# A change to a kernel

A Trainium2 kernel in raw Bass for eight cores. Each change is traced through the code before it is run; then its result is given, and at the end why.

## The inputs

From the reference program:

~~~python
D_MODEL = 1024
BATCH = 8
SEQ = 2048
DEPTH = 2
SG_WIDTH = D_MODEL // 2
SG_CHUNK = 128
SG_GROUPS = 4
CV_WIDTH = D_MODEL // 2
CV_KERNEL = 31
HEAD_DIM = 64
N_Q_HEADS = D_MODEL // 2 // HEAD_DIM
N_KV_HEADS = N_Q_HEADS // 4
Q_WIDTH = N_Q_HEADS * HEAD_DIM
KV_WIDTH = N_KV_HEADS * HEAD_DIM
WINDOW = 128
ROPE_THETA = 10000.0
SC_WIDTH = D_MODEL // 2
SC_KERNEL = 3
N_BRANCH = 4
BRANCH_WIDTH = D_MODEL // 2
D_FF = -(-8 * D_MODEL // (3 * 256)) * 256
EPS = 1e-6
_PROJ_WIDTHS = (2 * SG_WIDTH, 2 * CV_WIDTH, Q_WIDTH, KV_WIDTH, KV_WIDTH, 3 * SC_WIDTH, N_BRANCH * D_MODEL)
PROJ_WIDTH = sum(_PROJ_WIDTHS)
PROJ_SPLITS = tuple(sum(_PROJ_WIDTHS[:i + 1]) for i in range(len(_PROJ_WIDTHS) - 1))
kernel_name = "hybrid_gated_four_mixer_block"
def setup_inputs(seed: int = 0) -> dict:
    key = jax.random.key(seed)
    ks = jax.random.split(key, 24)
    f32 = jnp.float32
    nrm = lambda k, shape, scale: jax.random.normal(k, shape, f32) * scale
    gain = lambda k, shape: 1.0 + 0.02 * jax.random.normal(k, shape, f32)
    return {
        "x": nrm(ks[0], (BATCH, SEQ, D_MODEL), 1.0),
        "norm_mix": gain(ks[1], (DEPTH, D_MODEL)),
        "w_in": nrm(ks[2], (DEPTH, D_MODEL, PROJ_WIDTH), D_MODEL ** -0.5),
        "sg_ln_g": gain(ks[3], (DEPTH, SG_WIDTH)),
        "sg_ln_b": nrm(ks[4], (DEPTH, SG_WIDTH), 0.02),
        "sg_w": nrm(ks[5], (DEPTH, SG_GROUPS, SG_CHUNK, SG_CHUNK), SG_CHUNK ** -0.5),
        "sg_b": 1.0 + nrm(ks[6], (DEPTH, SG_GROUPS, SG_CHUNK), 0.1),
        "cv_w": nrm(ks[7], (DEPTH, CV_KERNEL, CV_WIDTH), CV_KERNEL ** -0.5),
        "cv_b": nrm(ks[8], (DEPTH, CV_WIDTH), 0.02),
        "cv_ln_g": gain(ks[9], (DEPTH, CV_WIDTH)),
        "cv_ln_b": nrm(ks[10], (DEPTH, CV_WIDTH), 0.02),
        "attn_sinks": nrm(ks[11], (DEPTH, N_Q_HEADS), 1.0),
        "sc_w": nrm(ks[12], (DEPTH, SC_KERNEL, SC_WIDTH), SC_KERNEL ** -0.5),
        "w_branch": nrm(ks[13], (DEPTH, N_BRANCH, BRANCH_WIDTH, D_MODEL), BRANCH_WIDTH ** -0.5),
        "w_out": nrm(ks[14], (DEPTH, D_MODEL, D_MODEL), 0.5 * D_MODEL ** -0.5),
        "norm_ffn": gain(ks[15], (DEPTH, D_MODEL)),
        "w_gate_up": nrm(ks[16], (DEPTH, D_MODEL, 2 * D_FF), D_MODEL ** -0.5),
        "w_down": nrm(ks[17], (DEPTH, D_FF, D_MODEL), D_FF ** -0.5),
        "norm_final": gain(ks[18], (D_MODEL,)),
    }
~~~

## The kernel

This version passes the check below. Parts that the changes do not touch are left out, as marked.

~~~python
import contextlib
import itertools
import numpy as np
import concourse.bass as bass
import concourse.mybir as mybir
from concourse.bass_utils import run_bass_kernel_spmd
F32 = mybir.dt.float32
BF16 = mybir.dt.bfloat16
AF = mybir.ActivationFunctionType
ALU = mybir.AluOpType
AX = mybir.AxisListType
D = 1024
# ... lines 13 to 168 left out
        before = self.free[i]
# ... lines 170 to 185 left out
    for H in range(NP):
# ... lines 187 to 240 left out
def _program(nc, known):
# ... lines 242 to 363 left out
    def pe_program():
# ... lines 365 to 386 left out
        def glu(H, c, b, ready=None):
# ... lines 388 to 407 left out
        def conv_pair(c, b):
            for k0 in range(0, 31, 8):
                conv(c, b, k0, min(k0 + 8, 31))
                conv(c + 1, b, k0, min(k0 + 8, 31))
                if c == 2 and b == 1 and k0 == 0:
                    channel_norm(0, 0)
# ... lines 414 to 556 left out
            pe.matmul(bank(p), lhsT=onesb, rhs=SA[b], start=True, stop=False)
            pe.wait_ge(*ev("n2_sq", H, b, 7))
            pe.matmul(bank(p), lhsT=onesb, rhs=HB[hb.at(("n2", H, b, 7))], start=False, stop=True).then_inc(*done("n2_mm", H, b))
        def up(H, f, b, ready=False):
            w = weight(H, "gu%d" % (f // 2))
            if f % 2 == 0 and b == 0:
                pe.wait_ge(*w_ev(H, "gu%d" % (f // 2)))
            o = f % 2 * 256
            g = take(("up_g", H, f, b), ("up_s", H, f, b))
            for k in range(8):
                if ready:
                    pe.wait_ge(*ev("n2_x", H, b, k))
                ins = pe.matmul(bank(g), lhsT=w[:, k * 512 + o:k * 512 + o + 128], rhs=XN[H % 2][:, k, cols(b)], start=k == 0, stop=k == 7)
            ins.then_inc(*done("up_g", H, f, b))
            p = take(("up_u", H, f, b), ("up_y", H, f, b))
            dense(bank(p), w, 512, o + 128, xr(H, b)).then_inc(*done("up_u", H, f, b))
        def down(H, j, c0, n):
            w = weight(H, "d%d" % j)
            if c0 == 0:
                pe.wait_ge(*w_ev(H, "d%d" % j))
            if j == 0:
                pe.wait_ge(*ev("up_y", H, 21, c0 // NB))
            p = bank(take(("dn", H, j, c0), ("dn_x", H, j, c0)), (n,))
            dense(p, w, 128, 0, lambda f: gT[:, f, c0:c0 + n], 22).then_inc(*done("dn_mm", H, j, c0))
        def channel_norm(H, b):
            p = take(("cl_1", H, b), ("cl_mean", H, b))
            if H == 0:
                pe.wait_ge(*ev("cv_y", 3, b))
            else:
                pe.wait_ge(*ev("conv_y", H, 3))
            dense(bank(p), onesb, 0, 0, lambda c: yC[:, c, cols(b)], 4).then_inc(*done("cl_1", H, b))
            p = take(("cl_2", H, b), ("cl_var", H, b))
            pe.wait_ge(*ev("cl_a", H, b))
            pe.matmul(bank(p), lhsT=onesb, rhs=SA[b], start=True, stop=False)
            pe.wait_ge(*ev("cl_sq", H, b, 3))
            pe.matmul(bank(p), lhsT=onesb, rhs=HB[hb.at(("cl", H, b, 3))], start=False, stop=True).then_inc(*done("cl_2", H, b))
        def norm_out(H, i, n):
            p = bank(take(("ny", H, i), ("ny_ln", H, i)), (n,))
            pe.wait_ge(*ev("yp_a" if H == 2 else "ny_a", H, i))
            pe.matmul(p, lhsT=onesb, rhs=SA[i % 2][:, 0:n], start=True, stop=False)
            pe.wait_ge(*ev("ny_sq", H, i, 7))
            pe.matmul(p, lhsT=onesb, rhs=HB[hb.at(("ny", H, i, 7))][:, 0:n], start=False, stop=True).then_inc(*done("ny_mm", H, i))
        def begin():
            pe.wait_ge(*ev("ones"))
            for k in range(8):
                norm1_part(0, k)
            pe.wait_ge(*w_ev(0, "cf0"))
            glu(0, 0, 0, 0)
            glu(0, 1, 0)
            for i, k0 in enumerate(range(0, 31, 8)):
                conv(0, 0, k0, min(k0 + 8, 31))
                if i:
                    norm1_part(1, 2 * i - 2)
                conv(1, 0, k0, min(k0 + 8, 31))
                if i:
                    norm1_part(1, 2 * i - 1)
            norm1_part(1, 6)
            norm1_part(1, 7)
            glu(0, 0, 1, 1)
            glu(0, 1, 1)
            conv_pair(0, 1)
            short(0, 0, 0)
            short(0, 0, 1)
            pe.wait_ge(*w_ev(0, "cf1"))
            glu(0, 2, 0)
            glu(0, 3, 0)
            table1(0)
            conv_pair(2, 0)
            glu(0, 2, 1)
            glu(0, 3, 1)
            conv_pair(2, 1)
        def mixers(H):
            if H:
                short(H, 0, 0)
                if H == 3:
                    norm_out(2, 0, NB)
                short(H, 0, 1)
                if H == 3:
                    norm_out(2, 1, NB)
            for b in range(2):
# ... lines 637 to 642 stand in the diff
                    query_turn(H, i - 1)
                query(H, i)
            gate_v(H, 0)
            query_turn(H, 7)
            for ti in range(1, 4):
                gate_v(H, ti)
            short(H, 1, 0)
            for ti in range(4, 8):
                gate_v(H, ti)
            short(H, 1, 1)
            short(H, 2, 0)
            for g in range(2):
                for b in range(2):
                    mix(H, g, b)
            short(H, 2, 1)
# ... lines 658 to 665 stand in the diff
            for j in range(8):
                for b in range(2):
                    for ni in range(3):
                        merge(H, j, b, ni)
                    attend(H, 2 * j + b + 1)
        def tail(H):
            last_gate(H, 0, 0)
            last_gate(H, 0, 1)
            attend(H, 17)
            last_gate(H, 1, 0)
            last_branch(H, 0, 0)
            last_branch(H, 0, 1)
            last_branch(H, 1, 0)
            merge_last(H, 1, 1)
            for j in range(2, 4):
                for b in range(2):
                    merge_last(H, j, b)
                    if H + 1 < NP and j == 3 and b == 0:
                        norm1(H + 1, 0)
            for b in range(2):
                for j in range(4, 8):
                    merge_last(H, j, b)
            for j in range(8):
                output(H, j, 0)
                if H + 1 < NP and j == 6:
                    norm1(H + 1, 1)
            for j in range(8):
                output(H, j, 1)
                if j == (5 if H + 1 < NP else 2):
                    norm2(H, 0)
            if H + 1 < NP:
                pe.wait_ge(*w_ev(H + 1, "cf0"))
                glu(H + 1, 0, 0, 0)
                glu(H + 1, 0, 1, 1)
                glu(H + 1, 1, 0)
                norm2(H, 1)
                glu(H + 1, 1, 1)
                pe.wait_ge(*w_ev(H + 1, "cf1"))
                for c in range(2, 4):
                    for b in range(2):
                        glu(H + 1, c, b)
                for f in range(22):
                    for b in range(2):
                        up(H, f, b, f == 0)
            else:
                for f in range(4):
                    up(H, f, 0, f == 0)
                    if f == 1:
                        norm2(H, 1)
                for f in range(4):
                    up(H, f, 1, f == 0)
                for f in range(4, 22):
                    for b in range(2):
                        up(H, f, b)
        def downs(H):
            for j in range(8):
                for b in range(2):
                    down(H, j, b * NB, NB)
                    if j == 4 and b == 1 and H == 1:
                        table1(1)
                    if j == 5:
                        channel_norm(H + 1, b)
        def downs_last(H):
            for j in range(4):
                for b in range(2):
                    down(H, j, b * NB, NB)
            for c0, n in _pieces(H, 4):
                for j in range(4, 8):
                    down(H, j, c0, n)
                    if c0 == NB and j in (5, 6):
                        norm_out(H, j - 5, 256)
                    if c0 > NB and j == 6:
                        norm_out(H, 2, 256)
            norm_out(H, 3, 256)
        begin()
        for H in range(NP):
            mixers(H)
            tail(H)
            if H + 1 < NP:
                downs(H)
            else:
                downs_last(H)
    def act_program():
# ... lines 749 to 797 left out
        def conv_out(c, b):
            ac.wait_ge(*ev("cv_mm", c, b))
            ac.activation(out=yC[:, c, cols(b)], in_=bank(banks.at(("cv", c, b))), func=AF.Identity,
                          bias=smalls[0][:, SM_CVB + c:SM_CVB + c + 1], scale=0.5).then_inc(*done("cv_y", c, b))
# ... lines 802 to 843 left out
        def channel_square(H, b, c):
            freed = ("cl_d", H, b, max(c, 1)) if c < 2 else (("cl_a", H, b) if c == 2 else ("cl_2", H, b))
            ac.wait_ge(*(ev("conv_y", H, c) if H else ev("cv_y", c, b)))
            s = fresh_half(("cl", H, b, c), freed)
            ac.activation(out=s, in_=yC[:, c, cols(b)], func=AF.Square).then_inc(*done("cl_sq", H, b, c))
        def channel_mean(H, b):
            ac.wait_ge(*ev("cl_1", H, b))
            m = fresh(("cl", H, b), ("cl_c", H, b, 3))
            ac.activation(out=m, in_=bank(banks.at(("cl_1", H, b))), func=AF.Identity, scale=1.0 / 512).then_inc(*done("cl_mean", H, b))
        def channel_root(H, b):
            ac.wait_ge(*ev("cl_var", H, b))
            inverse_root("cl", H, b, rs[b], rs[b], 1.0)
        def channel_out(H, b):
            tables(SILUS)
            for c in range(4):
                ac.wait_ge(*ev("cl_ct", H, b, c))
                ac.activation(out=yC[:, c, cols(b)], in_=FD[fd.at(("cl", H, b, c))], func=AF.Silu,
                              bias=sm_of(H)[:, SM_CVLB + c:SM_CVLB + c + 1],
                              scale=sm_of(H)[:, SM_CVG + c:SM_CVG + c + 1]).then_inc(*done("cl_y", H, b, c))
# ... lines 863 to 867 left out
            if e == 0:
                if t >= 4:
                    ac.wait_ge(*ev("att_t", H, t - 4))
                ac.wait_ge(*ev("att_m", H, t))
            for q in range(2):
                g = e * 2 + q
                ins = ac.activation(out=PU[t % 4][:, q, e, lo:lo + nk], in_=p[:, q, :], func=AF.Exp, bias=a[:, 4 + g:5 + g], scale=0.125,
                                    accum_out=a[:, 8 + g:9 + g])
            ins.then_inc(*done("att_x", H, t, e))
            if e == 1:
                ac.wait_ge(*ev("att_k", H, t))
                ac.activation(out=a[:, 16:20], in_=a[:, 12:16], func=AF.Exp).then_inc(*done("att_e", H, t))
        def turned(H, t):
            s0 = 2 if lone(H, t) else 0
            ac.wait_ge(*ev("att_t", H, t))
            ac.copy(out=PT[t % 4][:, s0:6, :], in_=bank(banks.at(("att_t", H, t)), (6, 128), BF16)[:, s0:6, :]).then_inc(*done("att_pt", H, t))
        def attended(H, t):
            n, hh = divmod(t, 2)
            ac.wait_ge(*ev("att_o", H, t))
            ac.copy(out=yAt[:, hh * 2:hh * 2 + 2, n * 128:(n + 1) * 128].rearrange("p g (e t) -> p e g t", e=2),
                    in_=bank(banks.at(("att_o", H, t)), (2, 2, 64))).then_inc(*done("att_y", H, t))
        def merge(H, j, b, ni):
            tables(EXPS, GELUS, SILUS)
            ac.wait_ge(*ev("mg_g", H, j, b, ni))
            s = fresh(("mg", H, j, b, ni), ("mg_m", H, j, b, ni))
            ac.activation(out=s, in_=bank(banks.at(("mg_g", H, j, b, ni))), func=AF.Tanh, scale=0.5).then_inc(*done("mg_s", H, j, b, ni))
        def merge_last(H, j, b):
            tables(EXPS, GELUS, SILUS)
            ac.wait_ge(*ev("ml_g", H, j, b))
            s = fresh(("ml", H, j, b), ("ml_m", H, j, b))
            ac.activation(out=s, in_=bank(banks.at(("ml_g", H, j, b))), func=AF.Tanh, scale=0.5).then_inc(*done("ml_s", H, j, b))
        def up(H, f, b):
            tables(SILUS)
            ac.wait_ge(*ev("up_g", H, f, b))
            s = fresh(("up", H, f, b), ("up_y", H, f, b))
            ac.activation(out=s, in_=bank(banks.at(("up_g", H, f, b))), func=AF.Silu).then_inc(*done("up_s", H, f, b))
        def ny_square(H, i, j):
            if H == 2:
                n, c0, at = NB, i * NB, i * NB
                freed = ("yp_d", H, i, max(j, 1)) if j < 6 else (("yp_a", H, i) if j == 6 else ("ny_mm", H, i))
            else:
                n, c0 = 256, i * 256
                at = c0 if i == 3 and j >= 4 else i // 2 * NB
                freed = ("ny_d", H, i, max(j, 1)) if j < 6 else (("ny_a", H, i) if j == 6 else ("ny_mm", H, i))
            ac.wait_ge(*ev("dn_x", H, j, at))
            s = fresh_half(("ny", H, i, j), freed)[:, 0:n]
            ac.activation(out=s, in_=xcur[:, j, c0:c0 + n], func=AF.Square).then_inc(*done("ny_sq", H, i, j))
        def ny_root(H, i):
            n = NB if H == 2 else 256
            r = rs[i] if H == 2 else rs[i // 2][:, i % 2 * 256:i % 2 * 256 + 256]
            ac.wait_ge(*ev("ny_mm", H, i))
            inverse_root("ny", H, i, r, bank(banks.at(("ny", H, i)), (n,)), 1.0 / D)
        def begin():
            ac.wait_ge(*ev("ones"))
            for k in range(8):
                n1_square(0, 0, k)
            n1_root(0, 0)
            glu(0, 0, 0)
            n1_square(0, 1, 0)
            n1_square(0, 1, 1)
            glu(0, 1, 0)
            for k in range(2, 8):
                n1_square(0, 1, k)
            n1_root(0, 1)
            conv_out(0, 0)
            conv_out(1, 0)
            glu(0, 0, 1)
            glu(0, 1, 1)
            conv_out(0, 1)
            conv_out(1, 1)
            short(0, 0, 0)
            short(0, 0, 1)
            glu(0, 2, 0)
            glu(0, 3, 0)
            conv_out(2, 0)
            conv_out(3, 0)
            glu(0, 2, 1)
            for c in range(4):
                channel_square(0, 0, c)
            glu(0, 3, 1)
# ... lines 948 to 955 stand in the diff
                if H == 3:
                    ny_root(2, 0)
                short(H, 0, 1)
                if H == 3:
                    ny_root(2, 1)
# ... lines 961 to 971 stand in the diff
            for ti in range(4, 8):
                gate_v(H, ti)
# ... lines 974 to 985 stand in the diff
                soft(H, u, 0)
                merge(H, j, b, 0)
                soft(H, u, 1)
                merge(H, j, b, 1)
                merge(H, j, b, 2)
                if u:
                    attended(H, u - 1)
                turned(H, u)
        def tail(H):
            more = H + 1 < NP
            merge_last(H, 0, 0)
            merge_last(H, 0, 1)
            attended(H, 15)
            for k, (j, b) in enumerate(((1, 0), (1, 1), (2, 0), (2, 1))):
                merge_last(H, j, b)
                if more:
                    n1_square(H + 1, 0, 2 * k)
                    n1_square(H + 1, 0, 2 * k + 1)
            merge_last(H, 3, 0)
            if more:
                n1_root(H + 1, 0)
            merge_last(H, 3, 1)
            for b in range(2):
                for j in range(4, 8):
                    merge_last(H, j, b)
            if more:
                for k in range(8):
                    n1_square(H + 1, 1, k)
                n1_root(H + 1, 1)
            for k in range(8):
                n2_square(H, 0, k)
            if more:
                for j in range(5):
                    n2_square(H, 1, j)
            n2_root(H, 0)
            for j in range(5 if more else 0, 8):
                n2_square(H, 1, j)
            if more:
                glu(H + 1, 0, 0)
                glu(H + 1, 0, 1)
                glu(H + 1, 1, 0)
                n2_root(H, 1)
                glu(H + 1, 1, 1)
                for c in range(2, 4):
                    for b in range(2):
                        glu(H + 1, c, b)
                order = _tap_order()
                taps = 12
                for f in range(22):
                    for b in range(2):
                        up(H, f, b)
                        for c, k in order[taps - _taps_beside(2 * f + b - 1):taps]:
                            if k == 30:
                                conv_done(H + 1, c)
                        taps += _taps_beside(2 * f + b)
            else:
                for b in range(2):
                    for f in range(4):
                        up(H, f, b)
                        if b == 0 and f == 1:
                            n2_root(H, 1)
                for f in range(4, 22):
                    for b in range(2):
                        up(H, f, b)
        def downs(H):
            N = H + 1
            for b in range(2):
                for c in range(3):
                    channel_square(N, b, c)
            conv_done(N, 3)
            for b in range(2):
                channel_square(N, b, 3)
            if H == 2:
                ny_square(H, 0, 0)
                ny_square(H, 1, 0)
                ny_square(H, 0, 1)
            channel_mean(N, 0)
            channel_root(N, 0)
            channel_mean(N, 1)
            channel_out(N, 0)
# ... lines 1066 to 1070 left out
            channel_root(N, 1)
            channel_out(N, 1)
# ... lines 1073 to 1096 left out
        for H in range(NP):
# ... lines 1098 to 1103 left out
    def dve_program():
# ... lines 1105 to 1271 left out
        def key_put(H, b):
            kt = QT[qt.at(("k", H, b))]
            ve.wait_ge(*ev("k_t", H, b))
            if b == 0:
                ve.wait_ge(*ev("fill_k", H, 1))
            for r in range(2):
                put_keys(H, kt, 2 + b * 8, 8, r).then_inc(*done("k_put", H, b, r))
            if b == 1:
                ve.tensor_copy(out=khist, in_=kt[:, 384:512]).then_inc(*done("k_keep", H))
# ... lines 1281 to 1381 left out
        def down(H, j, c0, n=NB):
# ... lines 1383 to 1388 left out
        def channel_mean(H, b):
            mean = FA[fa.at(("cl", H, b))]
            ve.wait_ge(*ev("cl_mean", H, b))
            sq = fresh(("cl_m", H, b), ("cl_var", H, b))
            tt(sq, mean, mean, ALU.mult).then_inc(*done("cl_m", H, b))
            for c in range(3):
                channel_sub(H, b, c)
            ve.wait_ge(*ev("cl_2", H, b))
            ve.wait_ge(*ev("cl_m", H, b))
            stt(rs[b], bank(banks.at(("cl_2", H, b))), 1.0 / 512, sq, ALU.mult, ALU.subtract).then_inc(*done("cl_var", H, b))
            channel_sub(H, b, 3)
        def channel_scale(H, b):
            ve.wait_ge(*ev("cl_rs", H, b))
            ve.wait_ge(*ev("cl_c", H, b, 3))
            for c in range(4):
                ct = FD[fd.at(("cl", H, b, c))]
                tt(ct, ct, rs[b], ALU.mult).then_inc(*done("cl_ct", H, b, c))
        def final(H, i, c0, n, j):
            r = rs[i] if H == 2 else rs[i // 2][:, i % 2 * 256:i % 2 * 256 + 256]
            x = xcur[:, j, c0:c0 + n]
            ve.wait_ge(*ev("ny_rs", H, i))
            stt(x, x, nfin[:, j:j + 1], r, ALU.mult, ALU.mult).then_inc(*done("fin", H, i, j))
        def ny_add(i, j):
            H = 3
            s = HB[hb.at(("ny", H, i, j))][:, 0:256]
            acc = rs[i // 2][:, i % 2 * 256:i % 2 * 256 + 256]
            ve.wait_ge(*ev("ny_sq", H, i, j))
            if j == 1:
                tt(acc, HB[hb.at(("ny", H, i, 0))][:, 0:256], s, ALU.add).then_inc(*done("ny_d", H, i, 1))
            elif j < 6:
                ve.wait_ge(*ev("ny_d", H, i, j - 1))
                tt(acc, acc, s, ALU.add).then_inc(*done("ny_d", H, i, j))
            else:
                if i >= 2:
                    ve.wait_ge(*ev("ny_mm", H, i - 2))
                ve.wait_ge(*ev("ny_d", H, i, j - 1))
                tt(SA[i % 2][:, 0:256], acc, s, ALU.add).then_inc(*done("ny_a", H, i))
        def final_pair(b, js):
            for j in js:
                final(2, b, b * NB, NB, j)
        def begin():
            setup()
            diagonal(0)
            for k in range(8):
                n1_scale(0, 0, k)
            glu_edge(0)
            diagonal(1)
            diagonal(2)
            glu(0, 0, 0)
            glu(0, 1, 0)
            diagonal(3)
            for k in range(8):
                n1_scale(0, 1, k)
            glu(0, 0, 1)
            glu(0, 1, 1)
            mask(0)
            short(0, 0, 0)
            short(0, 0, 1)
            glu(0, 2, 0)
            glu(0, 3, 0)
            offsets(0)
            glu(0, 2, 1)
            glu(0, 3, 1)
            keep_edge(0)
            channel_mean(0, 0)
            channel_scale(0, 0)
            ve.wait_ge(*ev("cv_mm", 3, 1))
            ve.wait_ge(*ev("hist", 1))
            for r in range(2):
                fill_queries(0, r)
            for r in range(2):
                fill_keys(0, r)
        def mixers(H):
            if H:
                short_edge(H, 0, 0)
                short_mul(H, 0, 0)
                if not first(H):
                    old_values(H, 0)
                short_keep(H, 0, 0)
                short_edge(H, 0, 1)
                short_taps(H, 0, 0)
                if not first(H):
                    old_values(H, 1)
                short_out(H, 0, 0)
                short_mul(H, 0, 1)
                short_keep(H, 0, 1)
                short_taps(H, 0, 1)
                short_out(H, 0, 1)
                if H == 3:
                    final_pair(0, FIN[0])
                    final_pair(1, FIN[0])
            key_a(H, 0)
            key_c(H, 0)
# ... lines 1482 to 1489 stand in the diff
                query_put(H, i - 1)
                if i < 7:
                    query_c(H, i)
                if H == 3 and i in (1, 3, 5):
                    for b in range(2):
                        final_pair(b, FIN[(i + 1) // 2])
            gate_stats(H, 0)
            query_c(H, 7)
            gate_stats(H, 1)
            gate_scale(H, 0)
            query_put(H, 7)
            gate_stats(H, 2)
            gate_scale(H, 1)
            gate_stats(H, 3)
            gate_scale(H, 2)
            short_edge(H, 1, 0)
            short_mul(H, 1, 0)
            gate_scale(H, 3)
            short_keep(H, 1, 0)
            short_taps(H, 1, 0)
            short_out(H, 1, 0)
            short_edge(H, 1, 1)
            gate_stats(H, 4)
            gate_stats(H, 5)
            gate_scale(H, 4)
            gate_stats(H, 6)
            gate_scale(H, 5)
            gate_stats(H, 7)
            gate_scale(H, 6)
            short_mul(H, 1, 1)
            gate_scale(H, 7)
            short_keep(H, 1, 1)
            short_taps(H, 1, 1)
            short_out(H, 1, 1)
            short_edge(H, 2, 0)
            short_mul(H, 2, 0)
            short_keep(H, 2, 0)
            short_taps(H, 2, 0)
            for g in range(2):
                for b in range(2):
                    mix(H, g, b)
            short_out(H, 2, 0)
            short(H, 2, 1)
# ... lines 1533 to 1543 stand in the diff
                soft_max(H, u)
                merge(H, j, b, 0)
                soft_scale(H, u)
                merge(H, j, b, 1)
                merge(H, j, b, 2)
        def tail(H):
            more = H + 1 < NP
            merge_last(H, 0, 0)
            merge_last(H, 0, 1)
            for k, (j, b) in enumerate(((1, 0), (1, 1), (2, 0), (2, 1))):
                merge_last(H, j, b)
                if more and k:
                    n1_add(H + 1, 0, 2 * k - 1)
                    n1_add(H + 1, 0, 2 * k)
            merge_last(H, 3, 0)
            if more:
                for k in range(8):
                    n1_scale(H + 1, 0, k)
            merge_last(H, 3, 1)
            for b in range(2):
                for j in range(4, 8):
                    merge_last(H, j, b)
            for j in range(8):
                if more and 1 <= j < 7:
                    n1_add(H + 1, 1, j)
                output(H, j, 0)
                if 1 <= j < 7 and not more:
                    n2_add(H, 0, j)
            if more:
                for k in range(8):
                    if k < 6:
                        n2_add(H, 0, k + 1)
                    n1_scale(H + 1, 1, k)
                    if k % 2:
                        output(H, k // 2, 1)
                for j in range(4, 8):
                    output(H, j, 1)
                glu_edge(H + 1)
                for k in range(1, 7):
                    n2_add(H, 1, k)
                for k in range(8):
                    n2_scale(H, 0, k)
            else:
                output(H, 0, 1)
                for k in range(8):
                    n2_scale(H, 0, k)
                    if k < 7:
                        output(H, k + 1, 1)
                for k in range(1, 7):
                    n2_add(H, 1, k)
            if more:
                glu(H + 1, 0, 0)
                glu(H + 1, 0, 1)
                conv_start()
                conv(H + 1, 2)
                glu(H + 1, 1, 0)
                conv(H + 1, 2)
                glu(H + 1, 1, 1)
                for k in range(8):
                    n2_scale(H, 1, k)
                for c, b in ((2, 0), (2, 1), (3, 0), (3, 1)):
                    glu(H + 1, c, b)
                    conv(H + 1, 2)
                keep_edge(H + 1)
                for f in range(22):
                    for b in range(2):
                        up(H, f, b)
                        conv(H + 1, _taps_beside(2 * f + b))
            else:
                up(H, 0, 0)
                up(H, 1, 0)
                for k in range(8):
                    n2_scale(H, 1, k)
                    if k == 3:
                        up(H, 2, 0)
                up(H, 3, 0)
                for f in range(4):
                    up(H, f, 1)
                for f in range(4, 22):
                    for b in range(2):
                        up(H, f, b)
        def downs(H):
# ... lines 1626 to 1650 left out
            channel_mean(N, 0)
            down(H, 5, NB)
            down(H, 6, 0)
            channel_scale(N, 0)
            channel_mean(N, 1)
            down(H, 6, NB)
            channel_scale(N, 1)
# ... lines 1658 to 1694 left out
        for H in range(NP):
# ... lines 1696 to 1701 left out
    def pool_program():
# ... lines 1703 to 1738 left out
                    *landed("w0", 0, ("cf0a", "cf0")[i]))
            po.wait_ge(*ev("xb2"))
            load(0, "sc0")
            load(0, "cf1")
            load(0, "kv")
        def load_mask(l):
            if l:
                po.wait_ge(*ev("mix_mm", 2 * l - 1, 3, 1))
            po.dma_start(out=wtril.rearrange("p g t -> p (g t)"), in_=sgw_d[l]).then_inc(*landed("sgw", l))
        def clear_values(H):
            if H:
                po.wait_ge(*ev("dn_mm", H - 1, 7, NB))
            else:
                po.wait_ge(*ev("cv_mm", 1, 1))
            for r in range(2):
                ins = po.memset(VP[r], 0.0)
            ins.then_inc(*done("vp_0", H))
        def old_values(H):
            po.wait_ge(*ev("vp_0", H))
            po.tensor_copy(out=V[:, 0, :], in_=V[:, 8, :]).then_inc(*done("v_old", H))
        def tt(out, in0, in1, op):
            return po.tensor_tensor(out=out, in0=in0, in1=in1, op=op)
        def key_sum(H, b):
            po.wait_ge(*ev("k_c", H, b))
            i, before = qt.take(("k", H, b), ("k_put", H, b, 1) if b == 0 else ("k_keep", H))
            if before is not None:
                po.wait_ge(*ev(*before))
            tt(QT[i], FD[fd.at(("k_a", H, b))], FD[fd.at(("k_c", H, b))], ALU.add).then_inc(*done("k_t", H, b))
        def query_sum(H, j):
            po.wait_ge(*ev("q_c", H, j))
            i, before = qt.take(("q", H, j), ("q_put", H, j, 1))
            if before is not None:
                po.wait_ge(*ev(*before))
            tt(QT[i], FD[fd.at(("q_a", H, j))], FD[fd.at(("q_c", H, j))], ALU.add).then_inc(*done("q_t", H, j))
        def gate_root(H, ti):
            po.wait_ge(*ev("gv_e", H, ti))
            tt(gst[:, ti, 9:10], gst[:, ti, 8:9], mhalf, ALU.pow).then_inc(*done("gv_p", H, ti))
        def mix(H, g, b):
            if g == 0 and b == 0:
                po.wait_ge(*ev("u_y", H, 7))
            po.wait_ge(*ev("mix_t", H, g, b))
            tt(yA[:, g, cols(b)], FD[fd.at(("mix", H, g, b))], uT[:, g, cols(b)], ALU.mult).then_inc(*done("mix_y", H, g, b))
        def merge(H, j, b, ni):
            x = xcur[:, j, cols(b)]
            if ni == 2:
                po.wait_ge(*ev("mg_x", H, j, b, 1))
            po.wait_ge(*ev("mg_m", H, j, b, ni))
            tt(x, x, FD[fd.at(("mg", H, j, b, ni))], ALU.add).then_inc(*done("mg_x", H, j, b, ni))
        def merge_last(H, j, b):
            if j == 0 and b == 0:
                po.wait_ge(*ev("mg_x", H, 7, 1, 2))
            po.wait_ge(*ev("ml_m", H, j, b))
            tt(mergedT[:, j, cols(b)], xcur[:, j, cols(b)], FD[fd.at(("ml", H, j, b))], ALU.add).then_inc(*done("ml_x", H, j, b))
        def channel_add(H, b, c):
            s = HB[hb.at(("cl", H, b, c))]
            po.wait_ge(*ev("cl_sq", H, b, c))
            if c == 1:
                if H:
                    po.wait_ge(*ev("n2_x", H - 1, b, 7))
                tt(rs[b], HB[hb.at(("cl", H, b, 0))], s, ALU.add).then_inc(*done("cl_d", H, b, 1))
            else:
                po.wait_ge(*ev("cl_d", H, b, 1))
                tt(SA[b], rs[b], s, ALU.add).then_inc(*done("cl_a", H, b))
        def ny_add(i, j):
            H = 2
            s = HB[hb.at(("ny", H, i, j))]
            acc = pr[i][:, 0:NB]
            po.wait_ge(*ev("ny_sq", H, i, j))
            if j == 1:
                tt(acc, HB[hb.at(("ny", H, i, 0))], s, ALU.add).then_inc(*done("yp_d", H, i, 1))
            elif j < 6:
                po.wait_ge(*ev("yp_d", H, i, j - 1))
                tt(acc, acc, s, ALU.add).then_inc(*done("yp_d", H, i, j))
            else:
                po.wait_ge(*ev("cl_2", H + 1, i))
                po.wait_ge(*ev("yp_d", H, i, j - 1))
                tt(SA[i], acc, s, ALU.add).then_inc(*done("yp_a", H, i))
        def begin():
            load_first()
            load_mask(0)
# ... lines 1819 to 1826 stand in the diff
                if H == 3:
                    for b in range(2):
                        ny_add(b, 6)
                clear_values(H)
                if not first(H):
                    old_values(H)
                load(H, "sc1")
            key_sum(H, 0)
            if H == 0:
                load(H, "sc1")
            key_sum(H, 1)
# ... lines 1838 to 1845 stand in the diff
            gate_root(H, 0)
            query_sum(H, 7)
            for ti in range(1, 6):
                gate_root(H, ti)
            for ti in range(6, 8):
                gate_root(H, ti)
            load(H, "b0")
            load(H, "g0")
            for g in range(2):
                for b in range(2):
                    mix(H, g, b)
            load(H, "g1")
            for g in range(2, 4):
                for b in range(2):
                    mix(H, g, b)
            load(H, "b1")
            for j in range(8):
                for b in range(2):
                    merge(H, j, b, 1)
                    if b == 1:
                        load(H, ("g2", "g3", "g4", "g5", "g6", "g7", "gc0", "gc1")[j])
                    merge(H, j, b, 2)
                    if H == 1 and j == 6 and b == 0:
                        load_mask(1)
                if j % 2:
                    load(H, ("b2", "b3", "bc", "o0")[j // 2])
        def tail(H):
            for j in range(4):
                for b in range(2):
                    merge_last(H, j, b)
            load(H, "o1")
            for b in range(2):
                for j in range(4, 8):
                    merge_last(H, j, b)
            if H + 1 < NP:
                load(H + 1, "cf1")
                load(H + 1, "cf0")
                for i in range(11):
                    load(H, "gu%d" % i)
            else:
                for i in (1, 0) + tuple(range(2, 11)):
                    load(H, "gu%d" % i)
            for i in range(4):
                load(H, "d%d" % i)
        def downs(H):
            N = H + 1
            load(H, "d4")
            for c in (1, 2):
                channel_add(N, 0, c)
            load(H, "d5")
            for c in (1, 2):
                channel_add(N, 1, c)
            load(H, "d6")
            load(H, "d7")
            load(N, "sc0")
            if H == 2:
                for j in range(1, 5):
                    for b in range(2):
                        ny_add(b, j)
            load(N, "kv")
            if H == 2:
                for b in range(2):
                    ny_add(b, 5)
            load(N, "u")
        begin()
        for H in range(NP):
            mixers(H)
            tail(H)
            if H + 1 < NP:
                downs(H)
            else:
                for j in range(4, 8):
                    load(H, "d%d" % j)
    def sp_program():
        sp = nc.sync
        def x_src(H):
            return x_d if lay(H) == 0 else xm_d
        def load_first():
            sp.dma_start(out=smalls[0], in_=small_d[0]).then_inc(*landed("small", 0))
            sp.dma_start(out=cst, in_=consts_d).then_inc(*landed("cst"))
# ... lines 1926 to 1975 left out
        for H in range(NP):
# ... lines 1977 to 2031 left out
~~~

## The check

Each version is built for the chip and then run in the instruction-level simulator with its race detector on. The run must end, and the outputs must be finite and agree with the reference within bounds. A version can fail by a data race, a semaphore race, a deadlock, NaN or inf, wrong values, a read of memory that it has not written, or a refusal by the build. The simulator fills memory that was never written with NaN and refuses most reads of bytes that still belong to an earlier tile.

## Change 1, to the kernel above

~~~diff
--- before.py
+++ after.py
@@ -637,6 +637,8 @@
                 keys(H, b)
                 values(H, b)
                 keys_turn(H, b)
+                if H == 0 and b == 0:
+                    channel_norm(H, 1)
             for i in range(8):
                 gate_u(H, i)
                 if i:
@@ -658,8 +660,6 @@
             for g in range(2, 4):
                 for b in range(2):
                     mix(H, g, b)
-            if H == 0:
-                channel_norm(H, 1)
             short(H, 3, 0)
             short(H, 3, 1)
             attend(H, 0)
@@ -948,8 +948,11 @@
             channel_mean(0, 0)
             channel_root(0, 0)
             channel_out(0, 0)
-            conv_out(2, 1)
-            conv_out(3, 1)
+            channel_square(0, 1, 0)
+            channel_square(0, 1, 1)
+            for c in (2, 3):
+                conv_out(c, 1)
+                channel_square(0, 1, c)
         def mixers(H):
             if H:
                 short(H, 0, 0)
@@ -961,11 +964,15 @@
             for b in range(2):
                 key(H, b)
                 values(H, b)
+                if H == 0:
+                    if b == 0:
+                        channel_mean(H, 1)
+                    else:
+                        channel_root(H, 1)
+                        channel_out(H, 1)
             for i in range(8):
                 gate_u(H, i)
                 query(H, i)
-                if H == 0 and i < 4:
-                    channel_square(H, 1, i)
             for ti in range(4):
                 gate_v(H, ti)
             short(H, 1, 0)
@@ -974,12 +981,7 @@
             short(H, 1, 1)
             short(H, 2, 0)
             short(H, 2, 1)
-            if H == 0:
-                channel_mean(H, 1)
-                channel_root(H, 1)
             short(H, 3, 0)
-            if H == 0:
-                channel_out(H, 1)
             short(H, 3, 1)
             for u in range(16):
                 j, b = divmod(u, 2)
@@ -1482,8 +1484,13 @@
             key_a(H, 1)
             key_put(H, 0)
             key_c(H, 1)
+            if H == 0:
+                channel_mean(H, 1)
+                key_put(H, 1)
+                channel_scale(H, 1)
             query_a(H, 0)
-            key_put(H, 1)
+            if H:
+                key_put(H, 1)
             query_c(H, 0)
             for i in range(1, 8):
                 query_a(H, i)
@@ -1533,11 +1540,7 @@
             for g in range(2, 4):
                 for b in range(2):
                     mix(H, g, b)
-            if H == 0:
-                channel_mean(H, 1)
             short(H, 3, 0)
-            if H == 0:
-                channel_scale(H, 1)
             short(H, 3, 1)
             for u in range(16):
                 j, b = divmod(u, 2)
@@ -1819,8 +1822,9 @@
             load(0, "u")
             clear_values(0)
             load(0, "q")
-            channel_add(0, 0, 1)
-            channel_add(0, 0, 2)
+            for b in range(2):
+                for c in (1, 2):
+                    channel_add(0, b, c)
         def mixers(H):
             if H:
                 load(H, "q")
@@ -1838,8 +1842,6 @@
             load(H, "gv")
             for i in range(6):
                 query_sum(H, i)
-                if H == 0 and i in (1, 3):
-                    channel_add(H, 1, i // 2 + 1)
             load(H, "sc2")
             query_sum(H, 6)
             load(H, "sc3")
~~~

### Trace

1. Hunks in order.
   - PE: `channel_norm(0, 1)` moves from before `short(0, 3, 0)` to after `keys_turn(0, 0)`. It takes two PSUM banks, `cl_1` and `cl_2`.
   - ACT `begin`: squares (0,1,0) and (0,1,1) precede `conv_out(2, 1)`. Squares 2 and 3 each follow their `conv_out`. These touch HB slots and yC.
   - ACT `mixers`: `channel_mean(0,1)` follows `values(0,0)`; `channel_root` and `channel_out` follow `values(0,1)`. The four old squares and the old mean, root and out go.
   - DVE: `channel_mean(0,1)`, `key_put(0,1)` and `channel_scale(0,1)` run in that order after `key_c(0,1)`. For H≥1 `key_put(H,1)` keeps its place.
   - Pool: `channel_add(0,1,1)` and `(0,1,2)` move to the end of `begin`, writing rs[1] and SA[1].

2. Coverage. Exactly one call of each kind remains for (0,1): PE norm 1, ACT squares 4, mean, root, out, Pool adds 2, DVE mean and scale. None is duplicated or lost. H≥1 still uses `downs`, so the guards `if H == 0` match. `key_put(0,1)` is called once for H=0 and once for H≥1.

3. ACT squares. `ac.wait_ge(*(ev("conv_y", H, c) if H else ev("cv_y", c, b)))` covers the read of yC[:, c, cols(1)]. For c=0 and 1, `conv_out(0,1)` and `conv_out(1,1)` stand earlier in `begin`. For c=2, `conv_out(2, 1)` is directly in front and its completion is waited for, so the same-engine read-after-write is closed by a semaphore. The same holds for c=3.

4. HB slots. Could `fresh_half` wait on something behind these squares? The latest earlier holders are ("cl",0,0,0..3), freed by `cl_d(0,0,1)`, `cl_a(0,0)` and `cl_2(0,0)`. The first two are Pool adds standing before the new ones. `cl_2(0,0)` is issued inside `conv_pair(2,1)` at `if c == 2 and b == 1 and k0 == 0`, and needs only `cl_a(0,0)`, `cl_sq(0,0,3)` and a bank. Were the ring short enough to reuse a (0,1) slot within the four, square 3 would wait on `cl_d(0,1,1)`, which needs only squares 0 and 1. No wait points backwards.

5. Pool adds. `channel_add(0,1,1)` writes rs[1] with no guard when H is 0 except `cl_sq(0,1,1)`. Does DVE `n1_scale(0,1,k)` still read rs[1]? The square follows `cv_y(1,1)`, hence `cv_mm(1,1)`, hence PE after `glu(0, 0, 1, 1)`, which streams the normalised half. The body of `glu` is left out, but its `ready` argument is passed here as for half 0, and the full eight-term contraction needs every scaled tile. The path to the Pool write thus passes through the scale results. `channel_add(0,1,2)` waits `cl_d(0,1,1)` before reading rs[1].

6. SA[1]. In `begin`, norm1 goes through `norm1_part` for each k, before the convolutions. The next printed reader is `rhs=SA[b]` in `channel_norm(0,1)`, behind `pe.wait_ge(*ev("cl_a", H, b))`. The next writers are in the tail.

7. Does Pool stall the chip by waiting for `cl_sq(0,1,2)` in `begin`? That square needs `cv_mm(2,1)`, which needs weights cf1 and the PE up to `conv_pair(2,1)`. `load(0, "cf1")` and `load(0, "kv")` are in `load_first`, and u and q are issued before the adds. `clear_values(0)` waits only on `cv_mm(1,1)`. Nothing the PE needs to reach that point lies behind the adds; `key_sum` and sc1 come afterwards and serve later work.

8. PE norm. First read: `pe.wait_ge(*ev("cv_y", 3, b))` with b=1. ACT issues conv_out 0, 1, 2, 3 for this half in order, and its queue is strict FIFO, so 3 implies the rest. Second part: `cl_a(0,1)` and `cl_sq(0,1,3)` come from Pool and ACT `begin`, neither behind any later PE result.

9. Cycle among the four engines around the keys. PE: keys(0,0), values(0,0), turn(0,0), cl_1, cl_2, keys(0,1), values(0,1), turn(0,1). ACT: key(0,0), values(0,0), mean, key(0,1), values(0,1), root, out. DVE: key_a/key_c for both halves, key_put(0,0), then mean. ACT mean needs cl_1, already issued ahead of keys(0,1). ACT key(0,1) needs PE keys(0,1), not DVE's mean. DVE mean needs `cl_mean`, `cl_2`, and its own `cl_m`. ACT root needs `cl_var` from that mean. DVE scale needs `cl_rs`; ACT out needs `cl_ct`. Each arrow runs forward.

10. `key_put(0,1)` stands between mean and scale, and waits `k_t(0,1)`. Pool `key_sum(0,1)` needs `k_c(0,1)`, which DVE issues before the mean. Pool's sc1 load sits between the two key sums; the body of `load` is left out, but that position is unchanged and the work newly placed in front of `key_put(0,1)` on DVE does not feed a Pool item. ACT root does not wait for the put.

11. Banks. `cl_1` is freed by ACT `cl_mean`, `cl_2` by DVE `cl_var`. Would PE need the `cl_2` bank again before turn(0,1), which DVE's `key_c(0,1)` may require? After `cl_2` only keys, values and turn for one half intervene. With eight banks, and four 128-column value tiles even taken one bank each, that is six takes, short of wrapping to `cl_2`. The allocator lines are left out, so this is a count and not a proof.

12. FA and FD. ACT mean takes an FA slot freed by `cl_c(0,1,3)`, which DVE reaches after `key_c(0,1)`. The depth of the ring is not printed. In FD, `cl_m` and four `cl` slots follow k_a and k_c; their releases are `k_t` from Pool, whose inputs DVE has already issued. `query_a(0,0)` may reuse a `cl` slot, freed by `cl_y(0,1,c)`, whose input `cl_ct` precedes it on DVE.

13. yC overwrite by `channel_out(0,1)`. It waits `cl_ct`, which follows `cl_rs`, then `cl_var`, then `cl_2`; `cl_2` follows the `cl_1` matmuls on the in-order PE. `channel_scale` waits `cl_c(0,1,3)`, so the reads in `channel_sub` are over. The squares precede on ACT and are covered through `cl_2`. No reader of old yC remains.

14. Weighing. No printed line gives a race or a cycle. Engine and operand pairings are those of the old calls; only order differs. The riskiest new access is the earlier Pool write of rs[1], closed by `po.wait_ge(*ev("cl_sq", H, b, c))` through `cv_mm(1,1)`. The remaining doubt is the unseen ring depths of steps 11 and 12. The forecast is a pass.

Verdict before the run: it passes the check (chance of passing: 86 in 100).

### Result

The version passed the check.

## Why change 1 passed

A near version deadlocked:

~~~text
DeadlockException: Deadlock detected!
simulate(): machine quiescent with 5 timeline(s) still parked — deadlock:
  Core 0: DVE waits for ACT, ACT waits for DVE.
  Core 0: DVE is stuck at I-17949 (EventSemaphore, just before kernel.py:1117): s_cl_y (Sem154) is 4 and must be >= 5. ACT I-14438 (Activation, kernel.py:860) would add 1, but comes 1 instruction after I-14437, where ACT is stuck; 27 more instructions would add to it.
[cut]
~~~

From that version to this one:

~~~diff
--- before.py
+++ after.py
@@ -1482,13 +1482,14 @@
             key_a(H, 0)
             key_c(H, 0)
-            if H == 0:
-                channel_mean(H, 1)
             key_a(H, 1)
             key_put(H, 0)
             key_c(H, 1)
             if H == 0:
+                channel_mean(H, 1)
+                key_put(H, 1)
                 channel_scale(H, 1)
             query_a(H, 0)
-            key_put(H, 1)
+            if H:
+                key_put(H, 1)
             query_c(H, 0)
             for i in range(1, 8):
~~~

The fragile place is the FD ring on DVE between `channel_mean(H, 1)` and `channel_scale(H, 1)`. The mean leaves tiles `FD[fd.at(("cl", H, b, c))]`. By the message they are released by `cl_y`, which ACT raises only after `ac.wait_ge(*ev("cl_ct", H, b, c))`, and `cl_ct` comes from `channel_scale`. Hence nothing on DVE between the two may need one of those slots back.

The near version put `key_a(H, 1)`, `key_put(H, 0)` and `key_c(H, 1)` there. `("k_a", H, b)` and `("k_c", H, b)` are FD tiles too. DVE stopped with `s_cl_y` at 4, needing 5. Four counts are half 0, and one plus "27 more" makes 32, so the missing count is the first `cl_y` of half 1. ACT was one instruction short of it, likely at the `cl_ct` wait. Which key call blocked is not named; the ring depth is not printed.

In the passing version both key halves precede the mean, and only `key_put(H, 1)` lies between. Its printed body waits on `k_t` and takes no FD tile, though `put_keys` is not printed. `query_a(H, 0)` follows the scale, so its wait can be met. The rule comes from the code and the message.

On a chip. No chip run of this version is shown, and a pass in the simulator leaves that open.

The trace in hindsight. The forecast was right. Step 12 decided it: releases of the key tiles are already fed, and `query_a(0,0)` comes after `cl_ct`. It did not say that nothing between mean and scale takes an FD slot; step 10 examined only the `k_t` wait there.

Step 4 is false in "needs only `cl_a(0,0)`, `cl_sq(0,0,3)` and a bank": PE reaches `cl_2(0,0)` only after `pe.wait_ge(*ev("cv_y", 3, b))` and the `cl_1` matmuls. That wait is met earlier on ACT, so the conclusion stands.

Step 6 is false in "before the convolutions": in PE `begin` the calls `norm1_part(1, k)` run among the convolutions of channels 0 and 1 for half 0, and the last three after them. All of them still precede `glu(0, 0, 1, 1)` and so `cv_mm(1, 1)`, which the Pool write of SA[1] follows, so its conclusion stands.

Steps 5, 11 and 12 rested in part on left-out lines (`glu`, the bank takes, the ring depths). The pass settles the deadlock doubts of 11 and 12 for this build.

To carry over. When a two-part step that holds ring slots is moved among other users of that ring, check that no take between the parts needs a slot whose release depends on the second part, later on the same engine.
